# A change to a kernel

A Trainium2 kernel in Tile for eight cores. Each change is traced through the code before it is run; then its result is given, and at the end why.

## The reference

~~~python
import math
import jax, jax.numpy as jnp
from jax import lax
import numpy as np
D_MODEL = 1024
BATCH = 1
SEQ = 1024
DEPTH = 1
CHUNK = 64
Q_BLOCK = 128
HEAD_DIM = 64
H_FOX = 8
H_CHK = 8
W_FOX = H_FOX * HEAD_DIM
W_CHK = H_CHK * HEAD_DIM
LEFT_CHUNKS = 8
MAX_REL = 128
N_REL = 2 * MAX_REL + 1
N_BRANCH = 2
D_FF = 4 * D_MODEL
EPS = 1e-6
NEG = -1e30
N_IN = 3 * W_FOX + H_FOX + 3 * W_CHK + N_BRANCH * D_MODEL
SPLITS = tuple(np.cumsum([W_FOX, W_FOX, W_FOX, H_FOX, W_CHK, W_CHK, W_CHK]).tolist())
kernel_name = "hybrid_fox_chunkattn_gated_block"
def rms_norm(x, g):
    xf = x.astype(jnp.float32)
    y = xf * lax.rsqrt(jnp.mean(xf * xf, axis=-1, keepdims=True) + EPS)
    return (y * g.astype(jnp.float32)).astype(x.dtype)
def to_heads(t, h):
    b, s, _ = t.shape
    return t.reshape(b, s, h, HEAD_DIM).transpose(0, 2, 1, 3)
def from_heads(t):
    b, h, s, d = t.shape
    return t.transpose(0, 2, 1, 3).reshape(b, s, h * d)
def forgetting_attention(q, k, v, log_f):
    b, h, s, d = q.shape
    nblk = s // Q_BLOCK
    scale = 1.0 / math.sqrt(d)
    c = jnp.cumsum(log_f, axis=-1)
    qb = q.reshape(b, h, nblk, Q_BLOCK, d).transpose(2, 0, 1, 3, 4)
    cb = c.reshape(b, h, nblk, Q_BLOCK).transpose(2, 0, 1, 3)
    key_pos = jnp.arange(s, dtype=jnp.int32)
    def block(args):
        qi, ci, i = args
        sc = jnp.einsum('bhqd,bhkd->bhqk', qi, k, preferred_element_type=jnp.float32)
        sc = sc * scale + ci[..., None] - c[:, :, None, :]
        tq = i * Q_BLOCK + jnp.arange(Q_BLOCK, dtype=jnp.int32)
        mask = key_pos[None, :] <= tq[:, None]
        sc = jnp.where(mask, sc, NEG)
        p = jax.nn.softmax(sc, axis=-1).astype(v.dtype)
        return jnp.einsum('bhqk,bhkd->bhqd', p, v)
    out = lax.map(block, (qb, cb, jnp.arange(nblk, dtype=jnp.int32)))
    return out.transpose(1, 2, 0, 3, 4).reshape(b, h, s, d)
def chunk_band_attention(q, k, v, rel_bias):
    b, h, s, d = q.shape
    nblk = s // Q_BLOCK
    scale = 1.0 / math.sqrt(d)
    pad = LEFT_CHUNKS * CHUNK
    band = pad + Q_BLOCK
    kp = jnp.pad(k, ((0, 0), (0, 0), (pad, 0), (0, 0)))
    vp = jnp.pad(v, ((0, 0), (0, 0), (pad, 0), (0, 0)))
    qb = q.reshape(b, h, nblk, Q_BLOCK, d).transpose(2, 0, 1, 3, 4)
    def block(args):
        qi, i = args
        p0 = i * Q_BLOCK
        kb = lax.dynamic_slice_in_dim(kp, p0, band, axis=2)
        vb = lax.dynamic_slice_in_dim(vp, p0, band, axis=2)
        tq = p0 + jnp.arange(Q_BLOCK, dtype=jnp.int32)
        sk = p0 - pad + jnp.arange(band, dtype=jnp.int32)
        cq = tq // CHUNK
        ck = sk // CHUNK
        valid = (sk[None, :] >= 0) & (ck[None, :] <= cq[:, None]) & (ck[None, :] >= cq[:, None] - LEFT_CHUNKS)
        rel = jnp.clip(tq[:, None] - sk[None, :], -MAX_REL, MAX_REL) + MAX_REL
        bias = rel_bias[:, rel].astype(jnp.float32)
        sc = jnp.einsum('bhqd,bhkd->bhqk', qi, kb, preferred_element_type=jnp.float32)
        sc = jnp.where(valid, sc * scale + bias[None], NEG)
        p = jax.nn.softmax(sc, axis=-1).astype(vb.dtype)
        return jnp.einsum('bhqk,bhkd->bhqd', p, vb)
    out = lax.map(block, (qb, jnp.arange(nblk, dtype=jnp.int32)))
    return out.transpose(1, 2, 0, 3, 4).reshape(b, h, s, d)
def setup_float32(seed: int = 0) -> dict:
    key = jax.random.key(0)
    ks = jax.random.split(key, 14)
    nrm = lambda k, shape, fan_in: jax.random.normal(k, shape, jnp.float32) * (fan_in ** -0.5)
    x = jax.random.normal(ks[0], (BATCH, SEQ, D_MODEL), jnp.float32)
    norm1 = 1.0 + 0.02 * jax.random.normal(ks[1], (DEPTH, D_MODEL), jnp.float32)
    w_in = nrm(ks[2], (DEPTH, D_MODEL, N_IN), D_MODEL)
    forget_bias = jnp.linspace(1.0, 6.0, H_FOX, dtype=jnp.float32)[None, :] + 0.1 * jax.random.normal(ks[3], (DEPTH, H_FOX), jnp.float32)
    rel_bias = 0.5 * jax.random.normal(ks[4], (DEPTH, H_CHK, N_REL), jnp.float32)
    w_branch_a = nrm(ks[5], (DEPTH, W_FOX, D_MODEL), W_FOX)
    w_branch_b = nrm(ks[6], (DEPTH, W_CHK, D_MODEL), W_CHK)
    w_out = nrm(ks[7], (DEPTH, D_MODEL, D_MODEL), D_MODEL)
    norm2 = 1.0 + 0.02 * jax.random.normal(ks[8], (DEPTH, D_MODEL), jnp.float32)
    w_up = nrm(ks[9], (DEPTH, D_MODEL, D_FF), D_MODEL)
    w_down = nrm(ks[10], (DEPTH, D_FF, D_MODEL), D_FF)
    final_norm = 1.0 + 0.02 * jax.random.normal(ks[11], (D_MODEL,), jnp.float32)
    return {"x": x, "norm1": norm1, "w_in": w_in, "forget_bias": forget_bias,
            "rel_bias": rel_bias, "w_branch_a": w_branch_a, "w_branch_b": w_branch_b,
            "w_out": w_out, "norm2": norm2, "w_up": w_up, "w_down": w_down,
            "final_norm": final_norm}
def reference_float32(x, norm1, w_in, forget_bias, rel_bias, w_branch_a, w_branch_b,
              w_out, norm2, w_up, w_down, final_norm):
    for l in range(DEPTH):
        h = rms_norm(x, norm1[l])
        proj = h @ w_in[l]
        qa, ka, va, fa, qc, kc, vc, gates = jnp.split(proj, SPLITS, axis=-1)
        log_f = jax.nn.log_sigmoid((fa + forget_bias[l]).astype(jnp.float32))
        log_f = log_f.transpose(0, 2, 1)
        o_a = from_heads(forgetting_attention(to_heads(qa, H_FOX), to_heads(ka, H_FOX),
                                              to_heads(va, H_FOX), log_f))
        o_b = from_heads(chunk_band_attention(to_heads(qc, H_CHK), to_heads(kc, H_CHK),
                                              to_heads(vc, H_CHK), rel_bias[l]))
        g_a, g_b = jnp.split(jax.nn.sigmoid(gates), N_BRANCH, axis=-1)
        merged = g_a * (o_a @ w_branch_a[l]) + g_b * (o_b @ w_branch_b[l])
        x = x + merged @ w_out[l]
        h2 = rms_norm(x, norm2[l])
        x = x + jnp.square(jax.nn.relu(h2 @ w_up[l])) @ w_down[l]
    return rms_norm(x, final_norm)
_drawn_inputs = setup_float32
def setup_float32(seed=0):
    import zlib
    import numpy as np
    out = dict(_drawn_inputs(seed))
    spreads = {}
    factors = {'norm1': 8.0, 'norm2': 9.905, 'final_norm': 7.974}
    for name, (base, spread) in spreads.items():
        noise = np.random.default_rng([zlib.crc32(name.encode()), seed]).standard_normal(out[name].shape)
        drawn = base * np.exp(spread * noise) if base else spread * noise
        out[name] = __import__('jax').numpy.asarray(drawn.astype(out[name].dtype))
    for name, factor in factors.items():
        out[name] = (out[name] * factor).astype(out[name].dtype)
    return out
def setup_inputs():
    return {k: jnp.asarray(v).astype(jnp.bfloat16) for k, v in setup_float32(0).items()}
def reference(**inputs):
    out = reference_float32(**{k: v.astype(jnp.float32) for k, v in inputs.items()})
    return jax.tree.map(lambda v: v.astype(jnp.bfloat16), out)
~~~

## The kernel

This version passes the check below.

~~~python
import concourse.bass as bass
from concourse import mybir
from concourse.libnrt import PhysicalAddress, get_dma_mask_from_physical, logical_to_physical_core_id
BF = mybir.dt.bfloat16
F32 = mybir.dt.float32
HF = mybir.dt.float16
ACT = mybir.ActivationFunctionType
ALU = mybir.AluOpType
AX = mybir.AxisListType
NEG = -1e30
GROUPS = [list(range(8))]
EPS = 1e-6
def input_shard_spec():
    eight = ("core_a", "core_b", "hbm")
    return {
        "x": (None, eight, None),
        "forget_bias": (None, eight),
        "rel_bias": (None, eight, None),
    }
def kernel(tc, ins, outs):
    with tc.manual_schedule():
        body(tc, ins, outs)
def body(tc, ins, outs):
    nc = tc.nc
    P = 128
    x = ins["x"][0]
    w_in = ins["w_in"][0]
    out = outs[0][0]
    def after(a, b):
        tc.add_manual_dep(a.ins, b.ins.name, mybir.DependencyInfo(mybir.DependencyClass.Sync, mybir.DependencyReason.DATA),
                          reason="load pacing")
    with (
        tc.sbuf_pool(name="const", bufs=1) as cp,
        tc.sbuf_pool(name="wts", bufs=1) as wp,
        tc.sbuf_pool(name="act", bufs=1) as ap_,
        tc.sbuf_pool(name="wk", bufs=2) as wk,
        tc.psum_pool(name="ps", bufs=1) as pp,
        tc.tile_pool(name="dram", bufs=1, space=bass.MemoryType.DRAM) as dp,
    ):
        nbufs = {"A": 3, "B": 2}
        def bank(tag, dt=F32):
            return pp.tile([P, 512 if dt == F32 else 1024], dt, name="b" + tag, tag=tag, bufs=nbufs.get(tag, 1))
        xo = ap_.tile([P, 1024], BF, name="xo")
        nc.sync.dma_start(out=xo[:], in_=x)
        rb = cp.tile([1, 384], BF, name="rb")
        nc.scalar.dma_start(out=rb[:, 0:257], in_=ins["rel_bias"][0])
        nr1 = cp.tile([P, P], BF, name="nr1", tag="nr1")
        nr2 = cp.tile([8, P], BF, name="nr2")
        nc.scalar.dma_start(out=nr1[0:8, :], in_=ins["norm1"][0].rearrange("(k p) -> k p", p=P))
        nc.scalar.preload_act_table_set("natural_log_exp_and_others")
        epsb = cp.tile([P, 1], F32, name="epsb")
        nc.vector.memset(epsb[:], EPS)
        pid = nc.sync.partition_id()
        wq = wp.tile([P, 8, 256], BF, name="wq", tag="wq")
        wv = wp.tile([P, 8, 129], BF, name="wv")
        w_in_r = w_in.rearrange("(k p) n -> p k n", p=P)
        def wq_load(t, g, off):
            return nc.sync.dma_start(out=t[:, :, 64 * g:64 * g + 64], in_=w_in_r[:, :, bass.ds(pid * 64 + off, 64)])
        for g, off in enumerate((0, 1544, 512, 2056)):
            wq_load(wq, g, off)
        ident = cp.tile([P, P], BF, name="ident")
        nc.gpsimd.memset(ident[:], 0.0)
        nc.gpsimd.affine_select(out=ident[:], in_=ident[:], compare_op=ALU.not_equal, fill=1.0,
                                base=0, pattern=[[-1, P]], channel_multiplier=1)
        identh = cp.tile([P, P], HF, name="identh", tag="idh")
        nc.gpsimd.tensor_copy(out=identh[:], in_=ident[:])
        xT = [wp.tile([P, 2, 8, 256], HF, name=f"xT{h}", tag=f"g2{h}") for h in range(2)]
        scope = tc.collective(replica_groups=GROUPS, shared_outs=[t[:] for t in xT], sems=4)
        cc = scope.__enter__()
        a0 = cp.tile([P, P], BF, name="a0")
        a1 = cp.tile([P, P], BF, name="a1")
        def hankel(v):
            return bass.AP(tensor=v.tensor, offset=v.offset, ap=[[1, P], [1, P]])
        rbd = dp.tile([1, 384], BF, name="rbd")
        nc.gpsimd.dma_start(out=a0[:], in_=hankel(ins["rel_bias"][0, 0:1, 1:2]))
        fb = cp.tile([P, 1], BF, name="fb")
        nc.gpsimd.dma_start(out=fb[:], in_=ins["forget_bias"][0:1, 0:1].to_broadcast([P, 1]))
        b256 = cp.tile([P, 1], BF, name="b256")
        def pe_warm(n, tag="E"):
            pw = bank(tag)
            for _ in range(n):
                nc.tensor.matmul(pw[:, 0:128], lhsT=ident[:], rhs=ident[:], start=True, stop=True)
        pe_warm(24)
        gT = cp.tile([P, 16], F32, name="gT")
        def norm_t(i, t):
            pg = bank("D", BF)
            nc.tensor.transpose(pg[:, 0:8], t, ident[0:8, 0:8])
            nc.vector.tensor_copy(out=gT[:, 8 * i:8 * i + 8], in_=pg[:, 0:8])
        def xk(k, b0, nb):
            return xT[k // 4][:, k // 2 % 2, b0:b0 + nb, k % 2 * P:k % 2 * P + P]
        junk = wk.tile([P, 1024], BF, name="junk", bufs=1)
        ss = wk.tile([P, 2], F32, name="ss", bufs=1)
        rstd = wk.tile([P, 1], F32, name="rstd", bufs=1)
        xn = wk.tile([P, 1024], HF, name="xn", tag="pT", bufs=3)
        xm = ap_.tile([P, 4, 256], HF, name="xm")
        nc.scalar.activation(out=junk[:, 0:512], in_=xo[:, 0:512], func=ACT.Square, accum_out=ss[:, 0:1])
        nc.vector.tensor_tensor_reduce(out=junk[:, 512:1024], in0=xo[:, 512:1024], in1=xo[:, 512:1024], scale=1.0 / 1024, scalar=EPS,
                                       op0=ALU.mult, op1=ALU.add, accum_out=ss[:, 1:2])
        nc.vector.tensor_copy(out=rb[:, 257:384], in_=rb[:, 256:257].to_broadcast([1, 127]))
        norm_t(0, nr1[0:8, :])
        pe_warm(6)
        nc.scalar.activation(out=rstd[:], in_=ss[:, 0:1], func=ACT.Ln, scale=1.0 / 1024, bias=ss[:, 1:2])
        nc.scalar.activation(out=rstd[:], in_=rstd[:], func=ACT.Exp, scale=-0.5)
        nc.scalar.dma_start(out=rbd[:], in_=rb[:])
        for c in (slice(0, 256), slice(256, 1024)):
            nc.vector.tensor_scalar(out=xn[:, c], in0=xo[:, c], scalar1=rstd[:], scalar2=None, op0=ALU.mult)
        incs = []
        for c in range(4):
            if c % 2 == 0:
                pt = bank("A", HF)
            else:
                pe_warm(4)
            for kk in range(2):
                k = 2 * c + kk
                nc.tensor.transpose(pt[:, k % 4 * P:k % 4 * P + P], xn[:, k * P:k * P + P], identh[:])
            src = pt[:, c % 2 * 256:c % 2 * 256 + 256].rearrange("p (k t) -> p k t", k=2)
            dst = xm[:, c, :].rearrange("p (k t) -> p k t", k=2)
            if c % 2 == 0:
                nc.vector.tensor_tensor(out=dst, in0=src, in1=gT[:, 2 * c:2 * c + 2].unsqueeze(2).to_broadcast([P, 2, P]), op=ALU.mult)
            else:
                for kk in range(2):
                    xlast = nc.scalar.activation(out=dst[:, kk], in_=src[:, kk], func=ACT.Copy, scale=gT[:, 2 * c + kk:2 * c + kk + 1])
            incs.append(cc.remote_dma_broadcast_einops(xT[c // 2][:, c % 2], xm[:, c, :], remote_sem=cc.sems[c], repeat="R p f -> S p R f"))
        for c in range(4):
            cc.wait_inc(cc.sems[c], incs[c], acquire=[xT[c // 2][:, c % 2]])
        scope.__exit__(None, None, None)
        nc.gpsimd.dma_start(out=b256[96:97, :], in_=ins["rel_bias"][0, 0:1, 256:257])
        nc.scalar.dma_start(out=a1[:], in_=hankel(rbd[0:1, 129:130]))
        nc.scalar.dma_start(out=nr2[:], in_=ins["norm2"][0].rearrange("(k p) -> k p", p=P))
        after(wq_load(wv, 0, 1024), xlast)
        wq_load(wv, 1, 2568)
        with nc.allow_non_contiguous_dma(reason="forget column"):
            nc.sync.dma_start(out=wv[:, :, 128:129], in_=w_in_r[:, :, bass.ds(pid + 1536, 1)])
        wg = wp.tile([P, 8, 256], BF, name="wg", tag="wg")
        for g in range(2):
            nc.sync.dma_start(out=wg[:, :, 128 * g:128 * g + 128], in_=w_in_r[:, :, bass.ds(pid * 128 + 3080 + 1024 * g, 128)])
        QA = ap_.tile([P, 1024], HF, name="QA", tag="QA")
        KA = ap_.tile([P, 1024], HF, name="KA", tag="KA")
        QC = ap_.tile([P, 1024], HF, name="QC", tag="QC")
        KC = ap_.tile([P, 1024], HF, name="KC", tag="KC")
        V = ap_.tile([P, 8, 2, 65], BF, name="V")
        for t in (KC, QC):
            nc.gpsimd.memset(t[64:128, :], 0.0)
        nc.gpsimd.memset(KC[64:65, :], -64.0)
        halves = [t[96:98, :].rearrange("p (b h t) -> p b h t", b=8, h=2) for t in (KC, QC)]
        nc.gpsimd.memset(halves[0][:, :, 0, :], -65504.0)
        nc.gpsimd.memset(halves[1][:, :, 1, :], 65504.0)
        nc.gpsimd.memset(KC[96:97, :], 1.0)
        nc.gpsimd.tensor_copy(out=QC[96:97, :], in_=b256[96:97, :].to_broadcast([1, 1024]))
        nc.gpsimd.memset(a0[0:64, 0:64], NEG)
        anti = cp.tile([P, P], BF, name="anti")
        nc.gpsimd.memset(anti[:], 0.0)
        nc.gpsimd.affine_select(out=anti[:], in_=anti[:], compare_op=ALU.not_equal, fill=1.0,
                                base=-127, pattern=[[1, P]], channel_multiplier=1)
        nc.gpsimd.memset(V[:, :, :, 64:65], 1.0)
        for t in (QA, KA):
            nc.gpsimd.memset(t[64:128, :], 0.0)
        nc.gpsimd.memset(KA[64:65, :], -64.0)
        nc.gpsimd.memset(QA[96:98, :], -64.0)
        mcau = cp.tile([P, P], BF, name="mcau")
        nc.gpsimd.memset(mcau[:], 0.0)
        nc.gpsimd.affine_select(out=mcau[:], in_=mcau[:], compare_op=ALU.is_ge, fill=NEG,
                                base=0, pattern=[[-1, P]], channel_multiplier=1)
        tri = cp.tile([P, P], F32, name="tri")
        nc.gpsimd.memset(tri[:], 1.0)
        nc.gpsimd.affine_select(out=tri[:], in_=tri[:], compare_op=ALU.is_ge, fill=0.0,
                                base=0, pattern=[[1, P]], channel_multiplier=-1)
        onesf = cp.tile([P, P], F32, name="onesf")
        nc.gpsimd.memset(onesf[:], 1.0)
        identf = cp.tile([P, P], F32, name="identf")
        nc.gpsimd.tensor_copy(out=identf[:], in_=ident[:])
        ident2 = cp.tile([P, P], BF, name="ident2")
        nc.gpsimd.tensor_scalar(out=ident2[:], in0=ident[:], scalar1=2.0, scalar2=None, op0=ALU.mult)
        spair = cp.tile([P, P], F32, name="spair")
        for h in range(2):
            nc.gpsimd.tensor_tensor(out=spair[:, 64 * h:64 * h + 64], in0=identf[:, 0:64], in1=identf[:, 64:128], op=ALU.add)
        squad = cp.tile([P, P], F32, name="squad")
        for h in range(4):
            nc.gpsimd.tensor_tensor(out=squad[:, 32 * h:32 * h + 32], in0=spair[:, 0:32], in1=spair[:, 32:64], op=ALU.add)
        spairb = cp.tile([P, P], BF, name="spairb", tag="idh")
        squadb = cp.tile([P, P], BF, name="squadb", tag="nr1")
        nc.gpsimd.tensor_copy(out=spairb[:], in_=spair[:])
        nc.gpsimd.tensor_copy(out=squadb[:], in_=squad[:])
        fcol = wk.tile([P, 8], F32, name="fcol", bufs=1)
        vg = {}
        def vgroup(b0, tag):
            nb = min(3, 8 - b0)
            vg[b0] = pv = bank(tag)
            for j in range(nb):
                for k in range(8):
                    nc.tensor.matmul(pv[:, j * 129:j * 129 + 129], lhsT=xk(k, b0 + j, 1).squeeze(1),
                                     rhs=wv[:, k, :], start=(k == 0), stop=(k == 7))
        def vevict(b0):
            nb = min(3, 8 - b0)
            v3 = vg[b0][:, 0:nb * 129].rearrange("p (b c) -> p b c", c=129)
            nc.scalar.copy(out=V[:, b0:b0 + nb, :, 0:64], in_=v3[:, :, 0:128].rearrange("p b (h c) -> p b h c", h=2))
            nc.vector.tensor_scalar(out=fcol[:, b0:b0 + nb], in0=v3[:, :, 128], scalar1=fb[:], scalar2=None, op0=ALU.add)
        def qk_evict(typ, th):
            pq, pk = pqk[th]
            Q, K = (QA, KA) if typ == 0 else (QC, KC)
            s = slice(512 * th, 512 * th + 512)
            r = slice(64 * typ, 64 * typ + 64)
            nc.vector.tensor_copy(out=K[0:64, s], in_=pk[r, :])
            nc.scalar.activation(out=Q[0:64, s], in_=pq[r, :], func=ACT.Copy, scale=0.125)
        pe_warm(14)
        pqk = [(bank("A"), bank("A")), (bank("B"), bank("B"))]
        for c in range(4):
            for th in range(2):
                for k in (2 * c, 2 * c + 1):
                    for t, o in zip(pqk[th], (0, 128)):
                        nc.tensor.matmul(t[:], lhsT=wq[:, k, o:o + 128], rhs=xk(k, 4 * th, 4), start=(k == 0), stop=(k == 7))
        bnat = cp.tile([P, 256], BF, name="bnat")
        pbn = bank("D")
        for n, t in enumerate((a0, a1)):
            nc.tensor.matmul(pbn[:, P * n:P * n + P], lhsT=t[:], rhs=anti[:], start=True, stop=True)
        qk_evict(1, 0)
        nc.vector.tensor_copy(out=bnat[:], in_=pbn[:, 0:256])
        lab = wk.tile([P, 8], F32, name="lab", bufs=1)
        lf = wk.tile([P, 8], F32, name="lf", bufs=1)
        lx = wk.tile([P, 8], F32, name="lx", bufs=1)
        def forget1():
            nc.vector.scalar_tensor_tensor(out=lf[:], in0=fcol[:], scalar=0.0, in1=lab[:], op0=ALU.min, op1=ALU.subtract)
            nc.vector.tensor_tensor_scan(out=lx[:], data0=onesf[:, 0:8], data1=lf[:], initial=0.0, op0=ALU.mult, op1=ALU.add)
            nc.vector.tensor_tensor(out=lx[:], in0=lx[:], in1=lf[:], op=ALU.subtract)
        def forget2():
            pl = bank("D")
            nc.tensor.matmul(pl[0:8, 0:128], lhsT=lf[:], rhs=tri[:], start=True, stop=False)
            nc.tensor.matmul(pl[0:8, 0:128], lhsT=lx[:], rhs=onesf[:], start=False, stop=True)
            cs = wk.tile([8, P], F32, name="cs", bufs=1)
            cpc = wk.tile([8, 2, P], HF, name="cpc", bufs=1)
            nc.vector.tensor_scalar(out=cs[:], in0=pl[0:8, 0:128], scalar1=1.0 / 64, scalar2=None, op0=ALU.mult)
            nc.gpsimd.tensor_copy(out=cpc[:, 0, :], in_=cs[:])
            nc.gpsimd.tensor_tensor(out=cpc[:, 1, :], in0=cs[:], in1=cpc[:, 0, :], op=ALU.subtract)
            for i in range(2):
                nc.gpsimd.dma_start(out=KA[96 + i:97 + i, :].rearrange("o (b t) -> o b t", b=8), in_=cpc[:, i, :])
        wab = [wp.tile([P, 8, 512], BF, name=f"wab{h}", tag=f"g4{h}") for h in range(2)]
        wu = wp.tile([P, 8, 4096], BF, name="wu")
        wu_r = ins["w_up"][0].rearrange("(k p) n -> p k n", p=P)
        wd_r = ins["w_down"][0].rearrange("(k p) n -> p k n", p=P)
        wd = [None] * 8
        loads = []
        def load(o, i, dep=None):
            d = nc.sync.dma_start(out=o, in_=i)
            if len(loads) >= 3:
                after(d, loads[-3])
            if dep is not None:
                after(d, dep)
            loads.append(d)
        for b, n in enumerate(("w_branch_b", "w_branch_a")):
            for g in range(2):
                load(wab[1 - b][64 * g:64 * g + 64], ins[n][0].rearrange("(r p) n -> p r n", p=64)[:, :, 512 * g:512 * g + 512])
        def load_wu(c, dep=None):
            for h in range(2):
                load(wu[:, 4 * h:4 * h + 4, 512 * c:512 * c + 512], wu_r[:, 4 * h:4 * h + 4, 512 * c:512 * c + 512], dep)
        wo = wp.tile([P, 8, 1024], BF, name="wo", tag="g3")
        wo_r = ins["w_out"][0].rearrange("(k p) n -> p k n", p=P)
        gsrc = [ap_.tile([P, 8, P], BF, name=f"gsrc{g}", tag=f"gsrc{g}") for g in range(2)]
        gq = []
        def gate_unit(g, th):
            box = {}
            def mm(k):
                if k == 0:
                    box["p"] = bank("E")
                nc.tensor.matmul(box["p"][:], lhsT=wg[:, k, 128 * g:128 * g + 128], rhs=xk(k, 4 * th, 4),
                                 start=(k == 0), stop=(k == 7))
            def ev():
                nc.scalar.activation(out=gsrc[g][:, 4 * th:4 * th + 4, :],
                                     in_=box["p"][:].rearrange("p (s t) -> p s t", s=4), func=ACT.Tanh, scale=0.5)
            gq.extend([(lambda k=k: mm(k), ev if k == 7 else None) for k in range(8)])
        for g in (1, 0):
            for th in range(2):
                gate_unit(g, th)
        oT = [ap_.tile([P, 8, P], BF, name=f"oT{t}", tag=f"oT{t}") for t in range(2)]
        on = [ap_.tile([P, 8, 64], BF, name=f"on{t}") for t in range(2)]
        oall = [ap_.tile([P, 8, P], BF, name=f"oall{t}") for t in range(2)]
        gall = [ap_.tile([P, 8, P], BF, name=f"gall{g}") for g in range(2)]
        steps = [[(1, 0), (1, 1)], [(1, 2)], [(1, 3)], [(1, 4)], [(1, 5)], [(1, 6)], [(1, 7)],
                 [(0, 7)], [(0, 6)], [(0, 5)], [(0, 4)], [(0, 2), (0, 3)], [(0, 0), (0, 1)]]
        S = len(steps)
        state = {}
        def pack(s):
            banks = []
            for n, (typ, i) in enumerate(steps[s]):
                js = list(range(i + 1)) if typ == 0 else list(range(i, max(0, i - 4) - 1, -1))
                if not banks or len(banks[-1]) + len(js) > 4:
                    banks.append([])
                for j in js:
                    if len(banks[-1]) == 4:
                        banks.append([])
                    banks[-1].append((n, typ, i, j))
            return banks
        def score(d, typ, i, j, transposed):
            Q, K = (QA, KA) if typ == 0 else (QC, KC)
            qs, ks = slice(i * P, i * P + P), slice(j * P, j * P + P)
            extra = None
            kr = 98
            if typ == 0:
                if j == i:
                    extra = (mcau, ident)
            elif j >= i - 1:
                kr = 96
                extra = (anti, a0 if j == i else a1)
            elif j > i - 4:
                kr = 97
            l, r = (K[0:kr, ks], Q[0:kr, qs]) if transposed else (Q[0:kr, qs], K[0:kr, ks])
            extra = extra if transposed else None
            nc.tensor.matmul(d, lhsT=l, rhs=r, start=True, stop=extra is None)
            if extra is not None:
                nc.tensor.matmul(d, lhsT=extra[0][:], rhs=extra[1][:], start=False, stop=True)
        def nat(s):
            mx = wk.tile([P, 4], BF, name="mx", bufs=3)
            segs = []
            for pc in pack(s):
                sn = bank("A")
                for b, (n, typ, i, j) in enumerate(pc):
                    score(sn[:, b * P:b * P + P], typ, i, j, False)
                for n in sorted({e[0] for e in pc}):
                    mine = [(b, e) for b, e in enumerate(pc) if e[0] == n]
                    typ, i = mine[0][1][1:3]
                    if typ == 1:
                        add = [b for b, e in mine if e[3] >= i - 1]
                    else:
                        add = [b for b, e in mine if e[3] == i]
                    rest = [b for b, e in mine if b not in add]
                    for cs, m in ((rest, None), (add, mcau if typ == 0 else bnat)):
                        if cs:
                            segs.append((n, sn[:, cs[0] * P:(cs[-1] + 1) * P], m))
            for n in range(len(steps[s])):
                mine = [e for e in segs if e[0] == n]
                mp = wk.tile([P, 4], BF, name="mp", bufs=4) if len(mine) > 1 else None
                for e, (_, src, m) in enumerate(mine):
                    dst = mx[:, n:n + 1] if mp is None else mp[:, e:e + 1]
                    if m is None:
                        nc.vector.tensor_reduce(out=dst, in_=src, axis=AX.X, op=ALU.max)
                    else:
                        w = src.shape[-1]
                        nc.vector.tensor_tensor_reduce(out=junk[:, 0:w], in0=src, in1=m[:, 0:w], scale=1.0, scalar=-3.0e38,
                                                       op0=ALU.add, op1=ALU.max, accum_out=dst)
                if mp is not None:
                    nc.vector.tensor_reduce(out=mx[:, n:n + 1], in_=mp[:, 0:len(mine)], axis=AX.X, op=ALU.max)
            state[s] = mx
        def pmax(s, tag="D", eng="act"):
            its = steps[s]
            typ, i0 = its[0]
            Q = QA if typ == 0 else QC
            pm = bank(tag)
            for n in range(len(its)):
                nc.tensor.matmul(pm[:, n * P:n * P + P], lhsT=state[s][:, n:n + 1].to_broadcast([P, P]), rhs=ident[:], start=True, stop=True)
            w = len(its) * P
            if eng == "dve":
                nc.vector.tensor_scalar(out=Q[64:65, i0 * P:i0 * P + w], in0=pm[64:65, 0:w], scalar1=1.0 / 64, scalar2=None, op0=ALU.mult)
            else:
                nc.scalar.activation(out=Q[64:65, i0 * P:i0 * P + w], in_=pm[64:65, 0:w], func=ACT.Copy, scale=1.0 / 64)
        def st(s):
            pT = wk.tile([P, 1024], BF, name="pT", tag="pT", bufs=3)
            for a, pc in enumerate(pack(s)):
                sp = bank("B")
                for b, (n, typ, i, j) in enumerate(pc):
                    score(sp[:, b * P:b * P + P], typ, i, j, True)
                nc.scalar.activation(out=pT[:, 4 * a * P:(4 * a + len(pc)) * P], in_=sp[:, 0:len(pc) * P], func=ACT.Exp)
            state[s] = pT
        groups = {}
        def av(s):
            flat = [(4 * a + b, e) for a, pc in enumerate(pack(s)) for b, e in enumerate(pc)]
            for n, (typ, i) in enumerate(steps[s]):
                lo, cnt = (2 * (i // 2), 2) if typ == 0 and i < 4 else (4 * (i // 4), 4)
                g = (typ, lo)
                if g not in groups:
                    if lo == 0 and typ == 0:
                        groups[g] = [groups[0, 2][0], 0]
                    else:
                        groups[g] = [bank("A" if cnt == 2 else "C"), 0]
                pc = groups[g][0]
                mine = [(c, e[3]) for c, e in flat if e[0] == n]
                for b, (c, j) in enumerate(mine):
                    nc.tensor.matmul(pc[:, (i % 4) * 65:(i % 4) * 65 + 65], lhsT=state[s][:, c * P:c * P + P], rhs=V[:, j, typ, :],
                                     start=(b == 0), stop=(b == len(mine) - 1))
                groups[g][1] += 1
                if groups[g][1] == cnt:
                    c3 = pc[:, lo % 4 * 65:(lo % 4 + cnt) * 65].rearrange("p (i c) -> p i c", c=65)
                    rc = wk.tile([P, 4], F32, name="rc")
                    nc.vector.reciprocal(out=rc[:, 0:cnt], in_=c3[:, :, 64])
                    nc.vector.tensor_tensor(out=on[typ][:, lo:lo + cnt, :], in0=c3[:, :, 0:64],
                                            in1=rc[:, 0:cnt].unsqueeze(2).to_broadcast([P, cnt, 64]), op=ALU.mult)
        def otr(typ, h4, tag, n=4, eng=nc.scalar.copy):
            pt = bank(tag, BF)
            for b in range(n):
                for d in range(2):
                    nc.tensor.transpose(pt[64 * d:64 * d + 64, b * P:(b + 1) * P], on[typ][:, h4 + b, :], ident[:])
            return eng(out=oT[typ][:, h4:h4 + n, :].rearrange("p a b -> p (a b)"), in_=pt[:, 0:P * n])
        for k in range(0, 8, 2):
            load(wo[:, k:k + 2, :], wo_r[:, k:k + 2, :])
        for c in range(5):
            load_wu(c)
        done = []
        def settle():
            while done:
                done.pop(0)()
        def fill(n):
            for _ in range(n):
                if gq:
                    mm, ev = gq.pop(0)
                    settle()
                    mm()
                    if ev is not None:
                        done.append(ev)
        scope = tc.collective(replica_groups=GROUPS, shared_outs=[oall[0][:], oall[1][:], gall[0][:], gall[1][:]], sems=4)
        cc = scope.__enter__()
        incs = {}
        def send(n, dst, src):
            incs[n] = cc.remote_dma_broadcast_einops(dst[:], src[:], remote_sem=cc.sems[n], rearrange="R p S f -> S p R f")
        fills = {3: 3, 4: 3, 5: 2, 6: 3, 7: 3, 8: 2, 9: 4, 10: 4, 11: 3, 12: 2}
        for s in range(S):
            if s == 5:
                pmax(s - 1, eng="dve")
            nat(s)
            if 1 <= s <= 2:
                pmax(s - 1)
            if s == 0:
                qk_evict(0, 0)
                vgroup(0, "E")
                qk_evict(1, 1)
            if s == 1:
                vgroup(3, "C")
            if s == 2:
                vgroup(6, "E")
            if s >= 3 and s != 5:
                pmax(s - 1)
            if s == 3:
                nc.scalar.activation(out=lab[:], in_=lab[:], func=ACT.Ln, bias=1.0)
            fill(fills.get(s, 0))
            settle()
            if s == 0:
                qk_evict(0, 1)
                vevict(0)
            if s == 1:
                vevict(3)
            if s == 2:
                vevict(6)
                nc.scalar.activation(out=lab[:], in_=fcol[:], func=ACT.Abs)
            if s in (7, 9):
                otr(1, {7: 0, 9: 4}[s], "D", eng=nc.vector.tensor_copy)
            if s == 3:
                forget1()
            if s >= 1:
                st(s - 1)
            if s == 2:
                nc.scalar.activation(out=lab[:], in_=lab[:], func=ACT.Exp, scale=-1.0)
            if s == 9:
                send(1, oall[1], oT[1])
                send(3, gall[1], gsrc[1])
            if s == 4:
                nc.scalar.preload_act_table_set("exp_and_others")
            if s == S - 1:
                pmax(s, eng="dve")
                fill(2)
            if s >= 2:
                av(s - 2)
            if s == 3:
                forget2()
            if s == 10:
                norm_t(1, nr2[:])
        tmb = ap_.tile([P, 2, 4, P], BF, name="tmb", tag="R")
        def branch_pair(b, n, ps, col):
            for r in range(8):
                for g in range(2):
                    nc.tensor.matmul(ps[g][:, col:col + P], lhsT=wab[b][64 * g:64 * g + 64, r, n * P:n * P + P],
                                     rhs=oall[b][64 * g:64 * g + 64, r, :], start=(r == 0), stop=(r == 7))
        st(S - 1)
        av(S - 2)
        fill(99)
        settle()
        send(2, gall[0], gsrc[0])
        otr(0, 4, "A")
        otr(0, 2, "A", 2)
        av(S - 1)
        cc.wait_inc(cc.sems[1], incs[1], acquire=[oall[1][:]])
        cc.wait_inc(cc.sems[3], incs[3], acquire=[gall[1][:]])
        pb = [bank("D"), bank("C")]
        branch_pair(1, 0, pb, 0)
        ocopy = otr(0, 0, "A", 2)
        send(0, oall[0], oT[0])
        cc.wait_inc(cc.sems[2], incs[2], acquire=[gall[0][:]])
        cc.wait_inc(cc.sems[0], incs[0], acquire=[oall[0][:]])
        scope.__exit__(None, None, None)
        for n in (1, 2, 3):
            branch_pair(1, n, pb, n * P)
        GR = ((0, 64), (64, 32), (96, 32))
        pxs = [bank("B"), bank("B")]
        KO = (0, 1, 4, 5, 2, 3, 6, 7)
        def cols(g):
            return (slice(0, 512), slice(0, 256), slice(256, 512))[g]
        def rowmm(p, g, lhs, rhs, **kw):
            nt = GR[g][1]
            for d in range(128 // nt):
                nc.tensor.matmul(p[nt * d:nt * d + nt, :], lhsT=lhs, rhs=rhs(slice(8 * nt * d, 8 * nt * d + 8 * nt)), **kw)
        def resid(hf):
            for g in ((0,), (1, 2))[hf]:
                o, nt = GR[g]
                rowmm(pxs[hf][:, cols(g)], g, ident2[:, o:o + nt], lambda c: xo[:, c], start=(g < 2), stop=False)
        resid(0)
        for g in range(2):
            nc.vector.scalar_tensor_tensor(out=tmb[:, g], in0=gall[1][:, 4 * g:4 * g + 4, :], scalar=1.0,
                                           in1=pb[g][:].rearrange("p (n t) -> p n t", n=4), op0=ALU.add, op1=ALU.mult)
        for c in range(5, 8):
            load_wu(c, ocopy)
        mT = ap_.tile([P, 2, 2, 2, P], BF, name="mT", tag="KA")
        x1 = [ap_.tile([P, 512], F32, name=f"x1{h}", tag=f"gsrc{h}") for h in range(2)]
        x1b = ap_.tile([P, 2, 512], BF, name="x1b", tag="QA")
        hT = ap_.tile([P, 2, 8, 64], BF, name="hT", tag="KC")
        aT = [wp.tile([P, 32, 64], BF, name=f"aT{h}", tag=("wq", "wg")[h]) for h in range(2)]
        gf = [cp.tile([P, 512], BF, name="gfa"), cp.tile([P, 256], BF, name="gfq")]
        for t, nt in zip(gf, (64, 32)):
            w = 8 * nt
            for d in range(128 // nt):
                nc.scalar.dma_start(out=t[nt * d:nt * d + nt, :], in_=ins["final_norm"][w * d:w * d + w].unsqueeze(0).to_broadcast([nt, w]))
        tma = ap_.tile([P, 2, 2, 2, P], BF, name="tma", tag="QC")
        for q, tags in enumerate(("AA", "AC")):
            pa = [bank(t) for t in tags]
            for j in range(2):
                branch_pair(0, 2 * q + j, pa, j * P)
            for g in range(2):
                nc.vector.scalar_tensor_tensor(out=tma[:, q, g], in0=gall[0][:, 4 * g + 2 * q:4 * g + 2 * q + 2, :], scalar=1.0,
                                               in1=pa[g][:, 0:256].rearrange("p (n t) -> p n t", n=2), op0=ALU.add, op1=ALU.mult)
            nc.vector.tensor_tensor(out=mT[:, q], in0=tma[:, q], in1=tmb[:, :, 2 * q:2 * q + 2, :], op=ALU.add)
        ssx = wk.tile([P, 3], F32, name="ssx", bufs=1)
        vv = wk.tile([P, 3], F32, name="vv", bufs=1)
        ms = wk.tile([P, 3], F32, name="ms", bufs=1)
        nlv = wk.tile([P, 3], F32, name="nlv", bufs=1)
        def wout(hf, k):
            for g in ((0,), (1, 2))[hf]:
                o, nt = GR[g]
                rowmm(pxs[hf][:, cols(g)], g, mT[:, k // 2 % 2, k // 4, k % 2, o:o + nt], lambda c: wo[:, k, c], start=False, stop=(k == KO[-1] and g != 1))
        def xb(hf):
            nc.scalar.activation(out=x1b[:, hf, :], in_=pxs[hf][:], func=ACT.Copy, scale=0.5)
        def xf(hf):
            nc.vector.tensor_scalar(out=x1[hf][:], in0=pxs[hf][:], scalar1=0.5, scalar2=None, op0=ALU.mult)
        def htr(hf):
            pt = bank("D", BF)
            for c in range(4):
                nc.tensor.transpose(pt[:, c * P:(c + 1) * P], x1b[:, hf, c * P:(c + 1) * P], ident[:])
            if hf == 0:
                nc.vector.tensor_tensor(out=hT[:, 0].rearrange("p (d c) t -> p c d t", d=2), in0=pt[:, 0:512].rearrange("p (c d t) -> p c d t", c=4, d=2),
                                        in1=gT[:, 8:16].rearrange("p (d c) -> p c d", d=2).unsqueeze(3).to_broadcast([P, 4, 2, 64]), op=ALU.mult)
            else:
                for q in range(2):
                    nc.vector.tensor_tensor(out=hT[:, 1, :, 32 * q:32 * q + 32].rearrange("p (d c) t -> p c d t", d=4),
                                            in0=pt[:, 256 * q:256 * q + 256].rearrange("p (c d t) -> p c d t", c=2, d=4),
                                            in1=gT[:, 8:16].rearrange("p (d c) -> p c d", d=4).unsqueeze(3).to_broadcast([P, 2, 4, 32]), op=ALU.mult)
        def x1sq(gs):
            for g in gs:
                nc.scalar.activation(out=junk[:, 0:8 * GR[g][1]], in_=x1[min(g, 1)][:, cols(g)], func=ACT.Square, accum_out=ssx[:, g:g + 1])
        sx = wk.tile([P, 2, 3], BF, name="sx", bufs=1)
        def x1parts():
            nc.vector.tensor_copy(out=sx[:, 0], in_=ssx[:])
            nc.vector.tensor_tensor(out=sx[:, 1], in0=ssx[:], in1=sx[:, 0], op=ALU.subtract)
        def x1norm():
            pr = bank("C")
            for c, m in ((slice(0, 1), spairb), (slice(1, 3), squadb)):
                for n in range(2):
                    nc.tensor.matmul(pr[:, c], lhsT=m[:], rhs=sx[:, n, c], start=(n == 0), stop=(n == 1))
            nc.vector.tensor_scalar(out=vv[:], in0=pr[:, 0:3], scalar1=1.0 / 1024, scalar2=EPS, op0=ALU.mult, op1=ALU.add)
            nc.vector.reciprocal(out=ms[:], in_=vv[:])
            nc.scalar.activation(out=nlv[:], in_=ms[:], func=ACT.Ln)
        def xsplit():
            for g in range(2):
                nc.vector.tensor_scalar(out=x1[g][:, cols(g)], in0=x1[g][:, cols(g)], scalar1=vv[:, g:g + 1], scalar2=None, op0=ALU.mult)
            nc.vector.tensor_scalar(out=xhl[:, 0], in0=x1[1][:, cols(2)], scalar1=vv[:, 2:3], scalar2=None, op0=ALU.mult)
            nc.vector.scalar_tensor_tensor(out=xhl[:, 1], in0=x1[1][:, cols(2)], scalar=vv[:, 2:3], in1=xhl[:, 0], op0=ALU.mult, op1=ALU.subtract)
        for h in range(8):
            wd[h] = wp.tile([P, 4, 1024], BF, name=f"wd{h}", tag=f"g{(0, 1, 2, 4)[h // 2]}{h % 2}")
            for j in range(2):
                load(wd[h][:, 2 * j:2 * j + 2], wd_r[:, 4 * h + 2 * j:4 * h + 2 * j + 2, :])
        def up1(hf, q):
            pu = bank("A")
            for m in range(8):
                ff = (8 * q + m) * P
                for k in range(8):
                    nc.tensor.matmul(pu[:, m * 64:m * 64 + 64], lhsT=wu[:, k, ff:ff + P], rhs=hT[:, hf, k, :], start=(k == 0), stop=(k == 7))
            r = wk.tile([P, 512], BF, name="rl")
            nc.scalar.activation(out=r[:], in_=pu[:], func=ACT.Relu)
            nc.vector.tensor_tensor(out=aT[hf][:, 8 * q:8 * q + 8, :].rearrange("p a b -> p (a b)"), in0=r[:], in1=r[:], op=ALU.mult)
        def up2(q):
            pu = bank("A")
            for m in range(4):
                ff = (4 * q + m) * P
                for k in range(8):
                    nc.tensor.matmul(pu[:, m * P:m * P + P], lhsT=wu[:, k, ff:ff + P], rhs=hT[:, :, k, :], start=(k == 0), stop=(k == 7))
            r = wk.tile([P, 4, 2, 64], BF, name="rl")
            nc.scalar.activation(out=r[:].rearrange("p a h t -> p (a h t)"), in_=pu[:], func=ACT.Relu)
            for hf in range(2):
                nc.vector.tensor_tensor(out=aT[hf][:, 4 * q:4 * q + 4, :], in0=r[:, :, hf, :], in1=r[:, :, hf, :], op=ALU.mult)
        resid(1)
        for k in KO[:3]:
            wout(1, k)
        for k in KO:
            wout(0, k)
        xb(0)
        for k in KO[3:5]:
            wout(1, k)
        htr(0)
        for k in KO[5:]:
            wout(1, k)
        xb(1)
        up1(0, 0)
        htr(1)
        xf(0)
        xf(1)
        up1(0, 1)
        x1sq((0,))
        up1(1, 0)
        x1sq((1, 2))
        x1parts()
        up1(1, 1)
        nc.scalar.preload_act_table_set("natural_log_exp_and_others")
        x1norm()
        xhl = ap_.tile([P, 2, 256], BF, name="xhl", tag="QA")
        up2(4)
        xsplit()
        for q in range(5, 8):
            up2(q)
        yot = ap_.tile([P, 1024], BF, name="yot", tag="oT0")
        yat = wp.tile([P, 8192], BF, name="yat", tag="g3")
        for hf in range(2):
            nc.gpsimd.memset(yat[:, 4096 * hf:4096 * hf + 4096], 0.0)
        ssf = wk.tile([P, 3], F32, name="ssf", bufs=1)
        rf = wk.tile([P, 3], F32, name="rf", bufs=1)
        pds = []
        def down(g, k):
            o, nt = GR[g]
            hf = min(g, 1)
            if k == 0:
                pds.append(bank("BBA"[g]))
                if g == 2:
                    for n in range(2):
                        nc.tensor.matmul(pds[g][:, 0:8 * nt], lhsT=ident[:], rhs=xhl[:, n], start=(n == 0), stop=False)
            rowmm(pds[g][:, 0:8 * nt], g, aT[hf][:, k, o % 64:o % 64 + nt], lambda c: wd[k // 4][:, k % 4, c],
                  start=(k == 0 and g < 2), stop=(k == 31))
        def fin1(g):
            w = 8 * GR[g][1]
            x2 = x1[min(g, 1)][:, cols(g)]
            p = pds[g][:, 0:w]
            if g < 2:
                nc.vector.tensor_tensor(out=x2, in0=p, in1=x2, op=ALU.add)
            nc.scalar.activation(out=junk[:, 0:w], in_=x2 if g < 2 else p, func=ACT.Square, scale=ms[:, g:g + 1], accum_out=ssf[:, g:g + 1])
            nc.vector.tensor_tensor(out=x2, in0=x2 if g < 2 else p, in1=gf[min(g, 1)][:], op=ALU.mult)
        def fin2(g):
            o, nt = GR[g]
            w = 8 * nt
            pr = bank("C")
            nc.tensor.matmul(pr[:, 0:1], lhsT=(spair if g == 0 else squad)[:], rhs=ssf[:, g:g + 1], start=True, stop=True)
            nc.scalar.activation(out=rf[:, g:g + 1], in_=pr[:, 0:1], func=ACT.Ln, scale=1.0 / 1024, bias=epsb[:])
            nc.scalar.activation(out=rf[:, g:g + 1], in_=rf[:, g:g + 1], func=ACT.Exp, scale=-0.5, bias=nlv[:, g:g + 1])
            return nc.vector.tensor_scalar(out=ysrc(g), in0=x1[min(g, 1)][:, cols(g)], scalar1=rf[:, g:g + 1], scalar2=None, op0=ALU.mult)
        def ysrc(g):
            o, nt = GR[g]
            return yot[:, 8 * o:8 * o + 8 * nt]
        def yall(g):
            o, nt = GR[g]
            return yat[:, 64 * o:64 * o + 64 * nt].rearrange("p (r f) -> p r f", r=8)
        def gather(cc):
            parts = ((0, slice(0, 64)), (0, slice(64, P)), (1, slice(0, P)), (2, slice(0, 64)), (2, slice(64, P)))
            for arm in tc.SwitchCoreId([mybir.EngineType.Pool, mybir.EngineType.SP, mybir.EngineType.Activation]):
                rank = arm.logical % 8
                root = logical_to_physical_core_id(arm.logical - rank, arm.node_id_4, trn_type="TRN2")
                pa = PhysicalAddress.from_phys(root, node_id=arm.node_id_4)
                mask = get_dma_mask_from_physical(arm.pa.phys, root)
                for n, (g, ps) in enumerate(parts):
                    cc.remote_dma(yall(g)[ps, rank], ysrc(g)[ps], remote_sem=cc.sems[n], pid=pa.pnc, routing_id=pa.rid, dma_engine_mask=mask)
                if rank == 0:
                    masks = [get_dma_mask_from_physical(logical_to_physical_core_id(arm.logical + r, arm.node_id_4, trn_type="TRN2"), root)
                             for r in range(8)]
                    for n, (g, ps) in enumerate(parts):
                        cc.wait_inc(cc.sems[n], sum(bin(m).count("1") for m in masks), acquire=[yall(g)[ps]])
                    store(0, range(2))
                    store(1, range(4))
                    store(2, range(4))
        def store(g, ds):
            q0, q1, q2 = nc.sync, nc.scalar, nc.gpsimd
            o, nt = GR[g]
            o_r = out.rearrange("(r t) (d f) -> d t r f", r=8, d=128 // nt)
            for d in ds:
                ((q0, q0), (q0, q1, q2, q2), (q0, q1, q1, q1))[g][d].dma_start(out=o_r[d, o:o + nt], in_=yall(g)[nt * d:nt * d + nt])
        with tc.collective(replica_groups=GROUPS, shared_outs=[yat[:]], sems=5) as cc:
            for g, lo, hi in ((0, 0, 22), (1, 0, 22), (0, 22, 32), (1, 22, 32), (2, 0, 32)):
                for k in range(lo, hi):
                    down(g, k)
                    if g == 2 and k == 1:
                        fin2(0)
                        fin1(1)
                    if g == 2 and k == 18:
                        fin2(1)
                if hi == 32 and g != 1:
                    fin1(g)
            fin2(2)
            gather(cc)
~~~

## The check

Each version is built for the chip and then run in the instruction-level simulator with its race detector on. The run must end, and the outputs must be finite and agree with the reference within bounds. A version can fail by a data race, a semaphore race, a deadlock, NaN or inf, wrong values, a read of memory that it has not written, or a refusal by the build. The simulator fills memory that was never written with NaN and refuses most reads of bytes that still belong to an earlier tile. Tile gives a tile its slot at its first write; tiles of one tag take their slots in the order in which the code first writes them, while other ready work may be reordered; a deadlock over slots is found when the kernel is built.

## Change 1, to the kernel above

~~~diff
--- before.py
+++ after.py
@@ -289,13 +289,13 @@
                         banks.append([])
                     banks[-1].append((n, typ, i, j))
             return banks
-        def score(d, typ, i, j, transposed):
+        def score(d, typ, i, j, transposed, causal=True):
             Q, K = (QA, KA) if typ == 0 else (QC, KC)
             qs, ks = slice(i * P, i * P + P), slice(j * P, j * P + P)
             extra = None
             kr = 98
             if typ == 0:
-                if j == i:
+                if j == i and causal:
                     extra = (mcau, ident)
             elif j >= i - 1:
                 kr = 96
@@ -356,8 +356,12 @@
             for a, pc in enumerate(pack(s)):
                 sp = bank("B")
                 for b, (n, typ, i, j) in enumerate(pc):
-                    score(sp[:, b * P:b * P + P], typ, i, j, True)
+                    score(sp[:, b * P:b * P + P], typ, i, j, True, s == S - 1)
                 nc.scalar.activation(out=pT[:, 4 * a * P:(4 * a + len(pc)) * P], in_=sp[:, 0:len(pc) * P], func=ACT.Exp)
+                for b, (n, typ, i, j) in enumerate(pc):
+                    if typ == 0 and j == i and s < S - 1:
+                        d = pT[:, (4 * a + b) * P:(4 * a + b + 1) * P]
+                        nc.gpsimd.affine_select(out=d, in_=d, compare_op=ALU.is_ge, fill=0.0, base=0, pattern=[[1, P]], channel_multiplier=-1)
             state[s] = pT
         groups = {}
         def av(s):
~~~

### Trace

1. The diff, in order.
 - `score` gains `causal=True`, and `if j == i and causal:` gates the `(mcau, ident)` matmul. It touches a tag "B" PSUM bank, or a tag "A" bank from `nat`.
 - `st` passes `s == S - 1` as `causal`, so for s < 12 the diagonal type-0 block is scored without the mask.
 - After the Exp of a bank that holds such a block, `nc.gpsimd.affine_select` rewrites that [128,128] BF block of `pT` in place. No pool tag, semaphore or DMA is added.

2. Are other callers altered? `nat` calls `score(..., False)`, so `causal` stays True and `extra = extra if transposed else None` drops the extra as before. Its mask comes from `mcau` in `tensor_tensor_reduce`, so the row maximum still covers allowed keys only. For type 1 the `causal` flag is not consulted.

3. Which blocks change? `steps[7]` is `[(0, 7)]` and `steps[12]` is `[(0, 0), (0, 1)]`, with S = 13. Steps 7 to 11 lose the matmul mask: i = 7, 6, 5, 4, then 2 and 3. Step 12 keeps it. The matmul that stays gets `stop=extra is None`, now True, so the accumulation group is closed by its only matmul.

4. Are the columns right?
 - Step 7 packs j 0..3 and 4..7, so the diagonal has a=1, b=3 and column block 7.
 - Step 8 (i=6) has its diagonal at a=1, b=2, block 6.
 - Step 11 packs three entries for i=2 and four for i=3: 3+4 > 4 opens a new bank. Its diagonals are block 2 and block 7; block 3 is neither written nor read.
 - `av` uses the same `4 * a + b`. The addresses agree.

5. Is the triangle the right way round? Transposed, partitions are keys and columns are queries. The select keeps q - k >= 0 (`pattern=[[1, P]]`, `channel_multiplier=-1`), and the old term was `mcau[q, k]`, kept where q - k >= 0. The directions agree.

6. Is the new operand legal, and is it ordered? `pT` is BF in SBUF, so GpSimd's lack of a PSUM port is no matter. Exp writes the block on ScalarE, the select reads and writes it on GpSimd, and `av` reads it through `state[s][:, c * P:c * P + P]`. These are tracked tile accesses, so semaphores order them. Select and `av` both precede a slot's reuse by program order: three "pT" buffers, with `av(s - 2)` issued after `st(s - 1)`. On GpSimd's queue the selects begin at s=8, after forget2's work at s=3, and their own data wait is on ScalarE's Exp. No cycle appears.

7. What does Exp see now in the masked triangle? The exponent is q·k/8 - c_k - m_q, where m_q is the maximum over keys k <= q only. `QA[96:98]` of -64 times c/64 supplies -c_k, and `Q[64:65]` holds the maximum over 64 against -64. For k > q nothing bounds this at zero. Formerly NEG = -1e30 drove it to exp = 0.

8. How large is it? `factors` scales `norm1` by 8, so normalised rows have size about 8 and a projection with fan-in weights has spread about 8. A q·k/8 then has spread 8·8·sqrt(64)/8 = 64. Forget logits have spread 8 around a bias of 1 to 6. Even at bias 6, the mean of min(x, 0) is about 8·0.301 - 6·0.227 = 1.05 per position, so c falls by about 130 over a block of 128, and by more on lower-bias heads. For an early query row of block 7 against late keys, -c_k adds 100 or more, and with score spread 64 over many masked keys the excess over m_q passes 88.7 readily. Large preceding keys may raise m_q, but across 5 steps' blocks, 8 heads and about 8128 masked pairs per block, some excess above 88.7 is practically assured.

9. Is that excess harmless because it is selected away? fp32 exp above about 88.7 is +inf, and BF has the same exponent range, so `pT` holds inf after Exp. A true select puts 0 over it before `av`, so the output itself could be finite; a multiplying form would give NaN. The ScalarE page of the Trainium skill describes exp as overflowing far positive, with +Inf mapped to +Inf. No clamp stands before `func=ACT.Exp`. An infinity therefore appears on the way, whatever the select does with it.

10. Weighing. Geometry, ordering, tags and groups hold. The one fault found is unbounded Exp input in the future triangle, first met at step 7, on every schedule. Whether the check stops at an intermediate infinity that is then overwritten is not printed in the kernel, which leaves some chance of a pass. The forecast is a failure by inf at that Exp.

Verdict before the run: it produces NaN or inf (chance of passing: 25 in 100).

### Result

The version produced NaN or inf.

~~~text
concourse.bass_interp.WorkerFailure: Worker process crashed during simulation: 1 (exit code 1), 2 (exit code 1), 3 (exit code 1), 4 (exit code 1), 5 (exit code 1), 6 (exit code 1), 7 (exit code 1), 8 (exit code 1)
Worker 1 raised bass_rust.NonfiniteError: dt.float32@bB_758_set:[[512, 128], [1, 512]]_acted has 2591 nonfinite elements, 3.95355224609375%
(The other workers' errors are in this exception's `raised`, and on stderr.)
~~~

## Trying a fix

Steps 7 to 9 found it: 2591 nonfinite float32 elements of 128 × 512 (3.95355224609375%) in `bB_758_set`, the "B" bank under `func=ACT.Exp`. The check stops before the select. Diagonal scores need an upper bound before Exp; widening the row maximum instead could underflow allowed keys.

~~~diff
--- before.py
+++ after.py
@@ -358,4 +358,6 @@
                 for b, (n, typ, i, j) in enumerate(pc):
                     score(sp[:, b * P:b * P + P], typ, i, j, True, s == S - 1)
+                    if typ == 0 and j == i and s < S - 1:
+                        nc.vector.tensor_scalar(out=sp[:, b * P:b * P + P], in0=sp[:, b * P:b * P + P], scalar1=60.0, scalar2=None, op0=ALU.min)
                 nc.scalar.activation(out=pT[:, 4 * a * P:(4 * a + len(pc)) * P], in_=sp[:, 0:len(pc) * P], func=ACT.Exp)
                 for b, (n, typ, i, j) in enumerate(pc):
~~~

The minimum with 60 bounds Exp by about 1.1e26, finite in both dtypes, and the select then zeroes it. Allowed scores exceed zero only by the BF rounding of the maximum, far below 60. The in-place fp32 PSUM write is legal, and each diagonal is its bank's last block. New risk lies in VectorE's added place in the order between matmul and Exp, but it waits only on earlier work. Chance of passing: 90 in 100.

The patched version passed the check.

The pass confirms that bounding six diagonal blocks before Exp is enough for this check; the patched version was not run on a chip. It cures the overflow, since no infinity is formed, and keeps the mask in the select. It gives up a direct step from matmul to Exp: VectorE now stands between them. Numerical headroom beyond the check's inputs is not shown.

## Why change 1 failed

The deciding rule comes from the message: a non-finite activation result is refused even if a later instruction would overwrite it. Before the change the `(mcau, ident)` matmul added -1e30 to every future key of a diagonal block, so a maximum over the allowed keys was enough. The objection is the checker's: by the code, the select would put 0 over that triangle before `av` reads it (not run on a chip).

The trace in hindsight. The forecast was right, and by the true cause. Steps 7 to 9 decided it. Recounted, the pack positions in step 4 and the mean 1.05 and the 8128 pairs in step 8 hold. The size argument in step 8 was an estimate; the run bears out that the overflow is real. The open doubt of steps 9 and 10, whether an infinity that is later overwritten is refused, is settled: the activation result itself is refused. By the code the select writes 0 over the future keys with or without the clamp, so the clamp does not change what `av` reads there; it changes the activation result that this checker judges.

To carry over. When an additive mask before Exp is replaced by zeroing after it, check whether the subtracted maximum also covers the masked entries; if it does not, bound the exponent there, since this checker refuses an infinite activation result even when a later instruction overwrites it.
